# A change to a kernel

A Trainium2 kernel in raw Bass. Each change is traced through the code before it is run; then its result is given, and at the end why.

## The inputs

From the reference program:

~~~python
D_MODEL = 1024
BATCH = 1
SEQ = 256
DEPTH = 2
DEC_BATCH = 1
DEC_SEQ = 1024
PAST_LEN = 128
HEAD_DIM = 64
D_MIX = D_MODEL
D_DIL = 3 * D_MIX // 8
D_NA = D_MIX // 4
D_CONV = D_MIX - D_DIL - D_NA
N_DIL_HEADS = D_DIL // HEAD_DIM
N_NA_HEADS = D_NA // HEAD_DIM
D_IN = 3 * D_MIX
CONV_WIDTH = 3
DIL_BRANCHES = ((128, 1), (512, 4), (2048, 16))
DIL_BLOCK = 128
GRID_W = 64
NA_ROWS = 8
NA_COLS = 16
NA_COL_BLOCK = 16
NA_KEY_COLS = 32
ROPE_THETA = 10000.0
D_FF = -(-8 * D_MODEL // (3 * 256)) * 256
RMS_EPS = 1e-6
kernel_name = 'hybrid_bidir_conv_dilated_natten_encoder'
_drawn_inputs = setup_inputs
def setup_inputs(seed: int = 0) -> dict:
    key = jax.random.key(seed)
    ks = jax.random.split(key, 14)
    nrm = lambda k, shape, scale: jax.random.normal(k, shape, jnp.float32) * scale
    gain = lambda k: 1.0 + 0.05 * jax.random.normal(k, (DEPTH, D_MODEL), jnp.float32)
    return {
        'x_prompt': nrm(ks[0], (BATCH, SEQ, D_MODEL), 1.0),
        'x_sample': nrm(ks[1], (DEC_BATCH, DEC_SEQ, D_MODEL), 1.0),
        'g_pre_mix': gain(ks[2]),
        'w_in': nrm(ks[3], (DEPTH, D_MODEL, D_IN), D_MODEL ** -0.5),
        'conv_w': nrm(ks[4], (DEPTH, CONV_WIDTH, D_CONV), CONV_WIDTH ** -0.5),
        'rpb': nrm(ks[5], (DEPTH, N_NA_HEADS, 2 * NA_ROWS - 1, 2 * NA_COLS - 1), 0.2),
        'w_out': nrm(ks[6], (DEPTH, D_MIX, D_MODEL), D_MIX ** -0.5),
        'g_post_mix': gain(ks[7]),
        'g_pre_ffn': gain(ks[8]),
        'w_gate': nrm(ks[9], (DEPTH, D_MODEL, D_FF), D_MODEL ** -0.5),
        'w_up': nrm(ks[10], (DEPTH, D_MODEL, D_FF), D_MODEL ** -0.5),
        'w_down': nrm(ks[11], (DEPTH, D_FF, D_MODEL), D_FF ** -0.5),
        'g_post_ffn': gain(ks[12]),
    }
def setup_inputs(seed=0):
    import zlib
    import numpy as np
    out = dict(_drawn_inputs(seed))
    spreads = {}
    factors = {}
    for name, (base, spread) in spreads.items():
        noise = np.random.default_rng([zlib.crc32(name.encode()), seed]).standard_normal(out[name].shape)
        drawn = base * np.exp(spread * noise) if base else spread * noise
        out[name] = __import__('jax').numpy.asarray(drawn.astype(out[name].dtype))
    for name, factor in factors.items():
        out[name] = (out[name] * factor).astype(out[name].dtype)
    return out
~~~

## The kernel

This version passes the check below. Parts that the changes do not touch are left out, as marked.

~~~python
from contextlib import ExitStack
import numpy as np
import concourse.bass as bass
from concourse import mybir
F32 = mybir.dt.float32
F32R = mybir.dt.float32r
ALU = mybir.AluOpType
ACT = mybir.ActivationFunctionType
P = 128
DEPTH = 2
D = 1024
KT = D // P
S_SAMPLE, S_PROMPT = 1024, 256
T = S_SAMPLE + S_PROMPT
CHUNKS = ((0, 512), (512, 512), (1024, 256))
NCH = len(CHUNKS)
# ... lines 17 to 19 left out
D_IN = 3 * D
# ... lines 21 to 46 left out
SUM_BANK = 7
# ... lines 48 to 59 left out
class Numbered(dict):
    def __init__(self, keys):
        super().__init__()
        for key in keys:
            assert key not in self, key
            self[key] = len(self) + 1
        self.made = 0
    def step(self, key):
        self.made += 1
        assert self[key] == self.made, (key, self[key], self.made)
        return 1
# ... lines 71 to 80 left out
for L in range(DEPTH):
# ... lines 82 to 97 left out
SPLIT = Numbered(WEIGHTS)
# ... lines 99 to 109 left out
def gate_up(L, s, c=None):
# ... lines 111 to 116 left out
def last_stage(L):
    first = first_block(L + 1) if L + 1 < DEPTH else []
# ... lines 119 to 121 left out
def groups():
    order = first_block(0)
    for L in range(DEPTH):
# ... lines 125 to 136 left out
GROUP = Numbered(groups())
# ... lines 138 to 142 left out
YO_DONE = Numbered(OUT)
ACC_DONE = Numbered(DN)
FC = [(L, f, c) for L, kind, f, c in GU if kind == "u"]
GATES = [(L, f, c) for L, kind, f, c in GU if kind == "g"]
GATE, SIG, SGR = Numbered(GATES), Numbered(GATES), Numbered(GATES)
HID, HID_HI, HID_LO = Numbered(FC), Numbered(FC), Numbered(FC)
def drains():
    order = []
    for L in range(DEPTH):
# ... lines 152 to 156 left out
DRAIN = Numbered(drains())
ROPED = [g for g in DRAIN if g[1] in "kq" and g[2] in DIL]
SWAP, SINE, ROPE = Numbered(ROPED), Numbered(ROPED), Numbered(ROPED)
def splits():
    order = []
    for L in range(DEPTH):
# ... lines 163 to 168 left out
STACK_HI, STACK_LO = Numbered(splits()), Numbered(splits())
EVENTS = [(-1, "x", c) for c in range(NCH)]
for L in range(DEPTH):
    for ph in range(2):
        e = 2 * L + ph
        if e < 2 * DEPTH - 1:
            order = ("y0", "y1", "x0", "y2", "x1", "x2") if ph else ("y0", "x0", "y1", "y2", "x1", "x2")
# ... lines 176 to 182 stand in the diff
    return same[at - 1] if at else None
def between(first, second):
    order = []
    for item, n in first:
        order.append(item)
        for _ in range(n):
            order.append(second.pop(0))
# ... lines 190 to 194 left out
def squares():
    order = sum((eight(-1, "x", c) for c in range(NCH)), [])
    for L in range(DEPTH):
# ... lines 198 to 203 left out
        if L + 1 < DEPTH:
# ... lines 205 to 208 left out
SQUARE = Numbered(squares())
ON_VECTOR = [(2 * L + 1, "x", 0) for L in range(DEPTH - 1)]
ADD = Numbered([q for q in SQUARE if q[3] and q[:3] not in ON_VECTOR])
ADD_V = Numbered([q for q in SQUARE if q[3] and q[:3] in ON_VECTOR])
Z_STEPS = [q for q in SQUARE if q[1] == "x" and q[0] >= 0]
Z_LAST = [(2 * DEPTH - 1, "x", c, k) for c in range(NCH) for k in range(KT)]
Z_HALF = Numbered(Z_STEPS + Z_LAST)
Z = Numbered(Z_STEPS + Z_LAST)
XHI = Numbered([q for q in SQUARE if q[1] == "x"])
XLO = Numbered([q for q in SQUARE if q[1] == "x"])
TP_BASE = [0]
for nb in range(DEPTH * BLOCKS):
    TP_BASE.append(TP_BASE[-1] + quad_starts(units_of(nb % BLOCKS))[-1])
MIXED = Numbered([(L, c, n) for L in range(DEPTH) for c in range(NCH) for n in range(len(MIXED_PIECES))])
# ... lines 223 to 239 left out
def build(nc, xt, w_in, w_out, w_gate, w_up, w_down, gains, conv_w, rpb, tables, small, mixed,
          parked, out):
    with ExitStack() as ctx:
        at = [SCRATCH]
        def place(name, shape, dt=F32, offset=None):
            size = int(np.prod(shape[1:])) * 4
            if offset is None:
                offset, at[0] = at[0], at[0] + (size + 31) // 32 * 32
            assert offset + size <= TOP, (name, offset + size)
            return nc.alloc_sbuf_tensor_at(name, shape, dt, offset=offset)
        XH = [place(f"XH{c}", [P, KT, n], F32R) for c, (t0, n) in enumerate(CHUNKS)]
        x_at = at[0]
        XL = [place(f"XL{c}", [P, KT, n], F32R) for c, (t0, n) in enumerate(CHUNKS)]
        X = [place(f"X{c}", [P, KT, n], offset=x_at + KT * t0 * 4) for c, (t0, n) in enumerate(CHUNKS)]
        RS = place("RS", [P, T])
        w_at = at[0]
        at[0] += 5 * 8192
        EYE = place("EYE", [P, 2 * P + GRID_W])
# ... lines 258 to 264 stand in the diff
                [base + o for o in (91136, 57344, 65536, 73728, 32768)]
        WH = [place(f"WH{s}", [P, KT, P], F32R, offset=o) for s, o in enumerate(slots)]
        WL = [place(f"WL{s}", [P, KT, P], F32R, offset=o + 4096) for s, o in enumerate(slots)]
        RAW = [place(f"RAW{s}", [P, KT, P], offset=o + 4096) for s, o in enumerate(slots)]
        QS = [place(f"QS{h}", [P, T], F32R, offset=base + 5120 * h) for h in range(2)]
        KH = [place(f"KH{h}", [P, T], F32R, offset=base + 10240 + 5120 * h) for h in range(2)]
        KL = [place(f"KL{h}", [P, T], F32R, offset=base + 20480 + 5120 * h) for h in range(2)]
        V = place("V", [P, TILES, 2, P], F32R, offset=base + 30720)
        PR = place("PR", [P, 2, 1024], offset=base + 40960)
        pt = (w_at + 4 * 8192, base + 49152)
        PTH = [place(f"PTH{i}", [P, 2, 4, P], F32R, offset=o) for i, o in enumerate(pt)]
        PTL = [place(f"PTL{i}", [P, 2, 4, P], F32R, offset=o + 4096) for i, o in enumerate(pt)]
        TA = place("TA", [P, T + 4], offset=base + 57344)
        TB = place("TB", [P, T + 4], offset=base + 62496)
        TC = place("TC", [P, T + 4], offset=base + 67648)
        YB = place("YB", [P, T], offset=base + 72800)
        TAB = place("TAB", [P, 2 * T + 1920], offset=base + 77920)
        COS, SIN, LOG = TAB[:, 0:T], TAB[:, T:2 * T], TAB[:, 2 * T:]
        EB = place("EB", [P, 2, 14, GRID_W], offset=base + 77920)
        IB = place("IB", [P, 2, 10, GRID_W], offset=base + 85088)
        STAT = place("STAT", [P, 16], offset=base + 95840)
        NM, SM, RC, CW = STAT[:, 0:4], STAT[:, 4:8], STAT[:, 8:12], STAT[:, 12:15]
        OT = place("OT", [P, 2, HD], offset=base + 95904)
        YN = place("YN", [P, 2, P], offset=base + 96416)
        YO = [place(f"YO{c}", [P, KT, CHUNKS[c][1]], offset=base + o)
              for c, o in enumerate((0, 16384, 82944))]
        ACC = [place(f"ACC{c}", [P, KT, n], offset=base + KT * t0 * 4) for c, (t0, n) in enumerate(CHUNKS)]
        SQ = {k: place(f"SQ{k}", [P, 2, 512], offset=base + o) for k, o in (("y", 40960), ("x", 45056))}
        SS2 = place("SS2", [P, 256], offset=base + 81920)
        SS = {k: place(f"SS{k}", [P, 512], offset=base + o) for k, o in (("y", 49152), ("x", 51200))}
        RT = [place(f"RT{i}", [P, 512], offset=base + 53248 + 2048 * i) for i in range(2)]
        HH = [place(f"HH{t}", [P, T], F32R, offset=base + 57344 + 5120 * t) for t in range(2)]
        HL = [place(f"HL{t}", [P, T], F32R, offset=base + 67584 + 5120 * t) for t in range(2)]
        HF = [place(f"HF{t}", [P, T], offset=base + 67584 + 5120 * t) for t in range(2)]
        SG = place("SG", [P, T], offset=base + 77824)
        PS = ctx.enter_context(nc.psum_tensor("PS", [P, 8, 512], F32))
        def sem(name):
            return ctx.enter_context(nc.semaphore(name))
# ... lines 303 to 338 left out
        s_recip = sem("recip")
# ... lines 340 to 352 left out
        s_sig = sem("sig")
        s_sgr = sem("sgr")
        s_h = sem("h")
        s_hh = sem("hh")
        s_hl = sem("hl")
        s_acc = sem("acc")
        s_sq = sem("sq")
# ... lines 360 to 366 stand in the diff
        s_zh = sem("zh")
        s_z = sem("z")
        s_xh = sem("xh")
        s_xl = sem("xl")
        def final(unit):
            L, kind, i = unit
            return GROUP[(L, "d", i // 2, 2, KT - 1)] if kind == "d" else GROUP[unit + (2,)]
# ... lines 374 to 387 left out
        def span(c):
            return slice(CHUNKS[c][0], CHUNKS[c][0] + CHUNKS[c][1])
        block = ctx.enter_context(nc.Block())
        @block.sync
        def _(sp):
# ... lines 393 to 408 left out
            def chunk_of(flat, c):
                t0, n = CHUNKS[c]
# ... lines 411 to 421 left out
            def store(e, c):
                sp.wait_ge(s_z, Z[e, "x", c, KT - 1])
                dst = chunk_of(out if e == 2 * DEPTH - 1 else parked[e % 2], c)
# ... lines 425 to 430 left out
            def biases(L, j):
                sp.wait_ge(s_masked, NU * (BLOCKS * L + 3 + j))
                for half in range(2):
                    rows = slice(1, 15) if half == 0 else slice(0, 14)
                    for h in range(2):
                        sp.dma_start(EB[64 * half:64 * half + 64, h, :, :], rpb[L, 2 * j + h, :, rows, :]) \
# ... lines 437 to 451 left out
            for L in range(DEPTH):
# ... lines 453 to 470 left out
                for c, (t0, n) in enumerate(CHUNKS):
# ... lines 472 to 505 left out
                if L + 1 < DEPTH:
# ... lines 507 to 522 left out
            for c in range(NCH):
                sp.wait_ge(s_zst[c], 16 * 2 * DEPTH)
        @block.gpsimd
        def _(pool):
# ... lines 527 to 530 left out
                                        ALU.subtract).then_inc(s_lo, 1)
            def add(e, kind, c, k):
                if k == 0:
                    return
                n = CHUNKS[c][1]
                pool.wait_ge(s_sq, SQUARE[e, kind, c, k])
                if k > 1:
                    pool.wait_ge(s_add, ADD[e, kind, c, k - 1])
# ... lines 539 to 544 stand in the diff
                    .then_inc(s_sgr, SGR.step((L, f, c)))
            def gate_conv(L, j):
                for t0, n, o in CONV_PARTS:
                    pool.wait_ge(s_drained, DRAIN[L, "h", j, 2])
                    pool.wait_ge(s_edge, 3 * (3 * L + j + 1))
                    nc.gpsimd.tensor_tensor(TC[:, o:o + n], TA[:, t0:t0 + n], TB[:, t0:t0 + n],
                                            ALU.mult).then_inc(s_gated, 1)
            def convolved(L, j):
                for t0, n, o in CONV_PARTS:
                    pool.wait_ge(s_drained, DRAIN[L, "b", j, 2])
                    pool.wait_ge(s_tap, 3 * (3 * L + j + 1))
                    nc.gpsimd.tensor_tensor(TB[:, t0:t0 + n], TB[:, t0:t0 + n],
                                            TA[:, o - 1:o - 1 + n], ALU.mult).then_inc(s_convolved, 1)
            def mixed_low(L, c, m):
                b0, b1 = MIXED_PIECES[m]
                pool.wait_ge(s_mhi, MIXED[L, c, m])
                nc.gpsimd.tensor_tensor(XL[c][:, b0:b1, :], X[c][:, b0:b1, :],
                                        XH[c][:, b0:b1, :].bitcast(F32), ALU.subtract) \
# ... lines 563 to 571 stand in the diff
                for b in DIL:
                    if b:
                        low((L, "h", b))
                    low((L, "b", b))
                    low((L, "k", b + 1))
                    low((L, "q", b + 1))
                    gate_conv(L, b)
                    low((L, "v", b + 1))
# ... lines 580 to 585 left out
                for c, unit in ((0, 4), (1, 5), (2, None)):
                    for m in range(4):
                        mixed_low(L, c, m)
                    if unit:
                        low((L, "o", unit))
                low((L, "o", 6))
                low((L, "o", 7))
                e = 2 * L
# ... lines 594 to 599 stand in the diff
                            new += 1
                        if c == 1 and i == 7:
                            low((L, "g", 0))
# ... lines 603 to 613 stand in the diff
                    for f in (0, 1):
                        scaled_gate(L, f, c)
                for s in range(1, END):
                    for f in (2 * s, 2 * s + 1):
                        low((L, "g", f))
                        low((L, "u", f))
                    for c in range(NCH):
                        scaled_gate(L, 2 * s, c)
                    low((L, "d", 2 * s))
                    low((L, "d", 2 * s + 1))
                    for c in range(NCH):
                        scaled_gate(L, 2 * s + 1, c)
                f = 2 * END
                e = 2 * L + 1
                for i in (f, f + 1):
                    low((L, "g", i))
                    low((L, "u", i))
                scaled_gate(L, f, 0)
                scaled_gate(L, f + 1, 0)
                low((L, "d", f))
                low((L, "d", f + 1))
# ... lines 635 to 658 stand in the diff
                s = SLOT[unit]
                act.wait_ge(s_load[s], LOADED[unit])
                nc.scalar.activation(WH[s][:, :, :], RAW[s][:, :, :], ACT.Copy) \
                    .then_inc(s_hi, SPLIT.step(unit))
            def square(src, e, kind, c, k):
                n = CHUNKS[c][1]
                if k == 0:
                    before = earlier((e, kind, c))
                    if sums(e, kind, c) is SS2:
                        act.wait_ge(*added(KT - 1, e, kind, c - 1))
                    elif before:
                        act.wait_ge(s_sumd, SUMMED[before])
                    dst = sums(e, kind, c)[:, 0:n]
                else:
                    if k >= 3:
# ... lines 674 to 684 stand in the diff
                if kind == "y" and c == 2:
                    act.wait_ge(s_z, Z[e, "x", 0, KT - 1])
                dst = RT[c % 2][:, 0:n] if kind == "y" else RS[:, span(c)]
                nc.scalar.activation(dst, PS[:, SUM_BANK, 0:n], ACT.Copy) \
                    .then_inc(s_rstd, RSTD.step((e, kind, c)))
            def new_high(e, c, k):
                act.wait_ge(s_z, Z[e, "x", c, k])
                nc.scalar.activation(XH[c][:, k, :], stream(e)[c][:, k, :], ACT.Copy, scale=next_gain(e, k)) \
                    .then_inc(s_xh, XHI.step((e, "x", c, k)))
            def square_new(e, c, k):
                square(stream(e)[c][:, k, :], e, "x", c, k)
            def first_high(c, k):
                act.wait_ge(s_xin[k // 2 if c == 0 else 3 + c], 16)
                nc.scalar.activation(XH[c][:, k, :], ACC[c][:, k, :], ACT.Copy,
                                     scale=next_gain(-1, k)).then_inc(s_xh, XHI.step((-1, "x", c, k)))
            def swap(L, part, b, c):
# ... lines 701 to 703 left out
                ps = PS[:, bank_of(L, part, b, c), 0:CHUNKS[c][1]]
# ... lines 705 to 713 left out
            def split_k(L, b, c):
# ... lines 715 to 719 left out
                for h in range(2):
                    own = TB[64 * h:64 * h + 64, span(c)]
                    for half in (h, 1 - h):
                        ins = nc.scalar.activation(KH[h][64 * half:64 * half + 64, span(c)], own, ACT.Copy)
# ... lines 724 to 729 left out
            def split_v(nb, parts):
                for g in parts:
                    bank, a, n = VBANKS[g]
                    act.wait_ge(s_vt, 3 * nb + g + 1)
                    ps = PS[:, bank, 0:n * P].rearrange("p (t h d) -> p t h d", h=2, d=HD)
                    nc.scalar.activation(V[:, a:a + n, :, 0:HD], ps, ACT.Copy).then_inc(s_vh, 1)
            def attention(L, b, beside):
# ... lines 737 to 739 left out
                def exp(u):
                    i, h, k0, nkt = units[u]
                    act.wait_ge(s_masked, first + u + 1)
                    nc.scalar.activation(PR[:, u % 2, 0:nkt * P], PR[:, u % 2, 0:nkt * P], ACT.Exp,
                                         scale=-1.0, bias=NM[:, u % 4:u % 4 + 1],
                                         accum_out=SM[:, u % 4:u % 4 + 1]).then_inc(s_exped, 1)
                def o_low(u):
# ... lines 747 to 750 left out
                    nc.scalar.activation(OT[:, u % 2, :], PS[:, banks[u % 2], HD:P],
                                         ACT.Copy, scale=RC[:, u % 4:u % 4 + 1]).then_inc(s_o_tmp, 1)
                def y_block(i):
                    act.wait_ge(s_yt, TILES * nb + i + 1)
                    ps = PS[:, banks[1], 0:P]
                    if b == LAST:
                        c = min(i // 4, 2)
                        at = i * P - CHUNKS[c][0]
# ... lines 759 to 764 left out
                for u in range(NU + 2):
                    if u < NU:
                        for g, (a, n) in enumerate(quads(units[u][3])):
# ... lines 768 to 770 left out
                            nc.scalar.activation(
                                PTH[u % 2][:, g, 0:n, :].rearrange("p t q -> p (t q)"),
                                PS[:, 4 + g, 0:n * P], ACT.Copy).then_inc(s_pth, 1)
# ... lines 774 to 791 left out
            def out_drain(L, c, i):
                e, n = 2 * L, CHUNKS[c][1]
                ps = PS[:, OUT_BANK(c, i), 0:n]
# ... lines 795 to 801 left out
            def hidden_high(L, f, c):
                act.wait_ge(s_h, HID[L, f, c])
                nc.scalar.activation(HH[f % 2][:, span(c)], HF[f % 2][:, span(c)], ACT.Copy) \
                    .then_inc(s_hh, HID_HI.step((L, f, c)))
# ... lines 806 to 811 left out
            for k in range(KT):
                first_high(0, k)
                if k in (3, 5):
                    high((0, "q" if k == 3 else "v", 0))
            for c in (1, 2):
                for k in range(KT):
                    first_high(c, k)
# ... lines 819 to 827 stand in the diff
            high((0, "h", 0))
            for L in range(DEPTH):
                e = 2 * L - 1
# ... lines 831 to 837 stand in the diff
                split_k(L, 0, 0)
                split_q(L, 0, 0)
                swap(L, "k", 0, 2)
                swap(L, "q", 0, 2)
                for c in (1, 2):
                    split_k(L, 0, c)
                    split_q(L, 0, c)
# ... lines 845 to 884 left out
                    if b != LAST:
                        store_block(L, b)
                high((L, "o", 6))
                high((L, "o", 7))
                e = 2 * L
                for c in range(NCH):
                    new = squared = 0
# ... lines 892 to 898 stand in the diff
                            new += 1
                        for _ in range(SQUARE_PACE[i] if c == 1 else 0):
                            square_new(e, 0, squared)
                            squared += 1
# ... lines 903 to 916 stand in the diff
                    square_new(e, 1, k)
                hidden_high(L, 0, 0)
                silu(L, 1, 0)
# ... lines 920 to 933 stand in the diff
                    silu(L, f, 2)
                    hidden_high(L, f, 2)
                for s in range(1, END):
                    for f in (2 * s, 2 * s + 1):
                        high((L, "g", f))
                        high((L, "u", f))
                    for f in (2 * s, 2 * s + 1):
# ... lines 941 to 945 left out
                        for c in range(NCH):
                            hidden_high(L, f, c)
                f = 2 * END
                e = 2 * L + 1
                more_layers = L + 1 < DEPTH
# ... lines 951 to 953 left out
                silu(L, f, 0)
                hidden_high(L, f, 0)
                silu(L, f + 1, 0)
                high((L, "d", f))
                high((L, "d", f + 1))
                hidden_high(L, f + 1, 0)
                silu(L, f, 1)
# ... lines 961 to 967 stand in the diff
                silu(L, f + 1, 1)
                for k in range(2, 3) if more_layers else ():
                    new_high(e, 0, k)
                hidden_high(L, f + 1, 1)
                silu(L, f, 2)
                for k in range(KT):
                    square_acc(L, 1, k)
                    if more_layers and k in (1, 3, 5):
                        new_high(e, 0, 3 + k // 2)
                if more_layers:
# ... lines 978 to 984 stand in the diff
                hidden_high(L, f + 1, 2)
                if more_layers:
                    for k in range(KT):
# ... lines 988 to 994 stand in the diff
                    for k in range(4):
                        square_acc(L, 2, k)
                    new_high(e, 1, 4)
                    for k in range(4, KT):
# ... lines 999 to 1025 stand in the diff
                if k > 1:
                    dve.wait_ge(s_addv, ADD_V[e, kind, c, k - 1])
                nc.vector.tensor_tensor(SS[kind][:, 0:n], SS[kind][:, 0:n], SQ[kind][:, k % 2, 0:n],
                                        ALU.add).then_inc(s_addv, ADD_V.step((e, kind, c, k)))
            def step(e, c, k):
                Y = stream(e)[c]
                if k == 0:
                    dve.wait_ge(s_rstd, RSTD[e, "y", c])
                    dve.wait_ge(s_res[c], 16 * (e + 1))
                    if e % 2 == 0:
                        dve.wait_ge(s_yo, YO_DONE[e // 2, "o", KT - 1, c])
                if k < KT:
                    key, z = (e, "x", c, k), Y[:, k, :]
                    nc.vector.scalar_tensor_tensor(z, z, post_gain(e, k), RT[c % 2][:, 0:CHUNKS[c][1]],
                                                   ALU.mult, ALU.mult).then_inc(s_zh, Z_HALF.step(key))
                    dve.wait_ge(s_zh, Z_HALF[key])
                    nc.vector.tensor_tensor(z, z, X[c][:, k, :], ALU.add).then_inc(s_z, Z.step(key))
                if k and e < 2 * DEPTH - 1:
                    key = (e, "x", c, k - 1)
                    dve.wait_ge(s_xh, XHI[key])
                    nc.vector.scalar_tensor_tensor(XL[c][:, k - 1, :], Y[:, k - 1, :], next_gain(e, k - 1),
                                                   XH[c][:, k - 1, :].bitcast(F32), ALU.mult,
                                                   ALU.subtract).then_inc(s_xl, XLO.step(key))
# ... lines 1049 to 1055 left out
            def norm_tables(L, c):
                if c == 0:
                    dve.wait_ge(s_tab, 16 * (L + 1))
                dve.wait_ge(s_rstd, RSTD[2 * L - 1, "x", c])
# ... lines 1060 to 1062 left out
            def drain(L, part, b, c):
# ... lines 1064 to 1079 left out
                ps = PS[:, bank_of(*key), 0:CHUNKS[c][1]]
# ... lines 1081 to 1086 left out
            def rope(L, part, b, c):
# ... lines 1088 to 1099 left out
                nc.vector.tensor_tensor(Z, Z, turned, ALU.add).then_inc(s_rope, ROPE.step(key))
            def low_k(L, b, c):
                dve.wait_ge(s_stack_hi, STACK_HI[L, "k", b, c])
                for h in range(2):
                    own = slice(64 * h, 64 * h + 64)
                    for half in (h, 1 - h):
                        ins = nc.vector.tensor_tensor(KL[h][64 * half:64 * half + 64, span(c)],
# ... lines 1107 to 1116 left out
            def split_v(nb):
                for g, (bank, a, n) in enumerate(VBANKS):
                    dve.wait_ge(s_vh, 3 * nb + g + 1)
                    ps = PS[:, bank, 0:n * P].rearrange("p (t h d) -> p t h d", h=2, d=HD)
                    nc.vector.tensor_tensor(V[:, a:a + n, :, HD:P], ps, V[:, a:a + n, :, 0:HD].bitcast(F32),
                                            ALU.subtract).then_inc(s_vl, 1)
            def attention(L, b, table, beside=None):
# ... lines 1124 to 1126 left out
                def mask(u):
# ... lines 1128 to 1132 left out
                    ps = PS[:, 2 * (u % 2):2 * (u % 2) + 2, :].rearrange("p b n -> p (b n)")
                    nc.vector.tensor_tensor_reduce(PR[:, u % 2, 0:nkt * P], ps[:, 0:nkt * P],
                                                   table(i, h, nkt), -1.0, 3e38, ALU.add, ALU.min,
                                                   NM[:, u % 4:u % 4 + 1]).then_inc(s_masked, 1)
                def normalise(u):
# ... lines 1138 to 1141 left out
                    nc.vector.scalar_tensor_tensor(YN[:, i % 2, h * HD:h * HD + HD],
                                                   PS[:, banks[u % 2], 0:HD],
                                                   RC[:, u % 4:u % 4 + 1], OT[:, u % 2, :],
                                                   ALU.mult, ALU.add).then_inc(s_y, 1)
                def y_low(i):
                    c = min(i // 4, 2)
                    at = i * P - CHUNKS[c][0]
                    dve.wait_ge(s_yb, TILES * nb + i + 1)
                    nc.vector.tensor_tensor(XL[c][:, LAST, at:at + P], PS[:, banks[1], 0:P],
# ... lines 1151 to 1155 left out
                for u in range(NU + 2):
                    if beside is not None:
                        beside(u)
                    if u < NU:
                        for g, (a, n) in enumerate(quads(units[u][3])):
                            dve.wait_ge(s_pth, tp + starts[u] + g + 1)
                            high = PTH[u % 2][:, g, 0:n, :].rearrange("p t q -> p (t q)")
                            nc.vector.tensor_tensor(
                                PTL[u % 2][:, g, 0:n, :].rearrange("p t q -> p (t q)"),
                                PS[:, 4 + g, 0:n * P], high.bitcast(F32), ALU.subtract) \
# ... lines 1166 to 1168 left out
                    if u < NU:
                        dve.wait_ge(s_exped, first + u + 1)
                        nc.vector.reciprocal(RC[:, u % 4:u % 4 + 1], SM[:, u % 4:u % 4 + 1]) \
# ... lines 1172 to 1185 left out
            def gate(L, f, c):
                dve.wait_ge(s_group, GROUP[L, "g", f, c])
                nc.vector.tensor_tensor(SG[:, span(c)], PS[:, bank_of(L, "g", f, c), 0:CHUNKS[c][1]],
                                        RS[:, span(c)], ALU.mult).then_inc(s_gate, GATE.step((L, f, c)))
            def hidden(L, f, c):
                dve.wait_ge(s_group, GROUP[L, "u", f, c])
                dve.wait_ge(s_sgr, SGR[L, f, c])
                nc.vector.tensor_tensor(HF[f % 2][:, span(c)], PS[:, bank_of(L, "u", f, c), 0:CHUNKS[c][1]],
# ... lines 1194 to 1198 left out
            def accumulate(L, s, c, k):
# ... lines 1200 to 1203 left out
                ps = PS[:, bank_of(*key), 0:CHUNKS[c][1]]
                if s == 0:
                    ins = nc.vector.tensor_copy(ACC[c][:, k, :], ps)
                else:
                    ins = nc.vector.tensor_tensor(ACC[c][:, k, :], ACC[c][:, k, :], ps, ALU.add)
                ins.then_inc(s_acc, ACC_DONE.step(key))
            nc.vector.memset(EPSC[:, :], EPS).then_inc(s_eps, 1)
# ... lines 1211 to 1217 stand in the diff
                    if c == 2:
                        low_k(L, 0, 0)
                        low_q(L, 0, 0)
                    norm_tables(L, c)
# ... lines 1222 to 1229 stand in the diff
                    low_k(L, 0, c)
                    low_q(L, 0, c)
                for b in range(BLOCKS):
                    if b and b in DIL:
                        drain(L, "k", b, 0)
                        rope(L, "k", b, 0)
                        drain(L, "k", b, 1)
# ... lines 1237 to 1254 left out
                    if b in DIL:
                        for c in range(NCH):
                            drain(L, "c", b, c)
                        def convolution(u):
# ... lines 1259 to 1269 left out
                            if u in (11, 13):
                                tap = {11: 0, 13: 2}[u]
                                dve.wait_ge(s_tap, 3 * (3 * L + b) + (1 if tap == 0 else 2))
                                nc.vector.scalar_tensor_tensor(TA[:, 0:T + 1], TC[:, tap:tap + T + 1],
                                                               CW[:, tap:tap + 1], TA[:, 0:T + 1],
                                                               ALU.mult, ALU.add).then_inc(s_tap, 1)
# ... lines 1276 to 1278 left out
                    else:
# ... lines 1280 to 1296 left out
                        nc.vector.tensor_tensor(e3, e3, cmask.unsqueeze(1).to_broadcast([P, 28, GRID_W]),
                                                ALU.add).then_inc(s_biased, 1)
                        dve.wait_ge(s_biased, done + 1)
                        nc.vector.tensor_copy(IB[:, :, :, :], EB[:, :, 2:12, :]).then_inc(s_biased, 1)
                        dve.wait_ge(s_biased, done + 2)
                        nc.vector.memset(IB[0:64, :, 8:10, :], MASKED).then_inc(s_biased, 1)
                        nc.vector.memset(IB[64:128, :, 0:1, :], MASKED).then_inc(s_biased, 1)
                        nc.vector.memset(IB[64:128, :, 9:10, :], MASKED).then_inc(s_biased, 1)
# ... lines 1305 to 1331 stand in the diff
                    gate(L, f, 2)
                    hidden(L, f, 2)
                for c in range(NCH):
                    for k in range(KT):
                        accumulate(L, 0, c, k)
                for s in range(1, END):
                    for f in (2 * s, 2 * s + 1):
# ... lines 1339 to 1346 left out
                e = 2 * L + 1
                more_layers = L + 1 < DEPTH
                gate(L, f, 0)
                hidden(L, f, 0)
                gate(L, f + 1, 0)
                hidden(L, f + 1, 0)
                gate(L, f, 1)
# ... lines 1354 to 1360 stand in the diff
                step(e, 0, 2)
                hidden(L, f + 1, 1)
                gate(L, f, 2)
                for k in range(KT):
                    accumulate(L, END, 1, k)
                    if k in (1, 3, 5):
# ... lines 1367 to 1373 stand in the diff
                if more_layers:
                    for k in range(1, KT):
# ... lines 1376 to 1383 stand in the diff
                    for k in range(4, KT):
                        accumulate(L, END, 2, k)
                    for k in range(5, KT + 1):
                        step(e, 1, k)
                else:
                    for k in range(4):
                        step(e, 1, k)
                    for k in range(KT):
# ... lines 1392 to 1401 stand in the diff
                    dve.wait_ge(s_rstd, RSTD[e, "x", 0])
        @block.tensor
        def _(pe):
            def products(out, wh, wl, xh, xl, first, last):
                nc.tensor.matmul(out, wh, xh, start=first, stop=False)
                nc.tensor.matmul(out, wh, xl, start=False, stop=False)
                return nc.tensor.matmul(out, wl, xh, start=False, stop=last)
            def tiles(key, ts, order=tuple(range(KT))):
                c, s = key[3], SLOT[key[:3]]
                out = PS[:, bank_of(*key), 0:CHUNKS[c][1]]
# ... lines 1412 to 1427 left out
            def sum_squares(e, kind, c):
                pe.wait_ge(*added(KT - 1, e, kind, c))
                if SUMMED[e, kind, c] > 1:
                    pe.wait_ge(s_rstd, SUMMED[e, kind, c] - 1)
                for j in range(CHUNKS[c][1] // P):
                    last = nc.tensor.matmul(PS[:, SUM_BANK, j:j + 1], sums(e, kind, c)[:, j * P:(j + 1) * P],
                                            ones[:, 0:1], start=True, stop=True)
                last.then_inc(s_sumd, SUMMED.step((e, kind, c)))
            def spread(e, kind, c):
                pe.wait_ge(s_inverted, INVERTED[e, kind, c])
                for j in range(CHUNKS[c][1] // P):
                    last = nc.tensor.transpose(PS[:, SUM_BANK, j * P:(j + 1) * P],
                                               RI[:, j:j + 1].to_broadcast([P, P]), ident)
                last.then_inc(s_spread, SPREAD.step((e, kind, c)))
# ... lines 1442 to 1478 left out
            def turn_v(nb):
                for g, (bank, a, n) in enumerate(VBANKS):
                    if g == 2:
                        pe.wait_ge(s_vl, 3 * nb + 1)
                    for j in range(n):
                        t = a + j
                        last = nc.tensor.transpose(PS[:, bank, j * P:(j + 1) * P],
                                                   YB[:, t * P:(t + 1) * P], ident)
                    last.then_inc(s_vt, 1)
            def attention(L, b, beside=None):
# ... lines 1489 to 1491 left out
                def scores(u):
# ... lines 1493 to 1496 left out
                    for a, n in quads(nkt):
                        keys = slice((k0 + a) * P, (k0 + a + n) * P)
                        bank = PS[:, 2 * (u % 2) + a // 4, 0:n * P]
# ... lines 1500 to 1502 left out
                def turn(u):
# ... lines 1504 to 1507 left out
                    for g, (a, n) in enumerate(quads(nkt)):
                        for j in range(n):
                            last = nc.tensor.transpose(
                                PS[:, 4 + g, j * P:(j + 1) * P],
                                PR[:, u % 2, (a + j) * P:(a + j + 1) * P], ident)
                        last.then_inc(s_tp, 1)
                def values(u):
# ... lines 1515 to 1523 left out
                    o = PS[:, banks[u % 2], 0:P]
# ... lines 1525 to 1532 left out
                def turn_y(i):
                    pe.wait_ge(s_y, first + 2 * i + 2)
                    nc.tensor.transpose(PS[:, banks[1], 0:P], YN[:, i % 2, :], ident).then_inc(s_yt, 1)
# ... lines 1536 to 1584 left out
            def down_groups(L, s, c, event=None):
                t0, n = CHUNKS[c]
                pe.wait_ge(s_lo, SPLIT[L, "d", 2 * s + 1])
                pe.wait_ge(s_hl, HID_LO[L, 2 * s + 1, c])
                for k in range(KT):
# ... lines 1590 to 1595 left out
                    for t in range(2):
                        w = SLOT[L, "d", 2 * s + t]
                        last = products(PS[:, bank_of(*key), 0:n], WH[w][:, k, :], WL[w][:, k, :],
# ... lines 1599 to 1603 left out
            for L in range(DEPTH):
# ... lines 1605 to 1623 left out
                for b in range(BLOCKS):
# ... lines 1625 to 1627 left out
                    if b in DIL:
                        conv_first(L, b)
                        def convolution(u, half):
# ... lines 1631 to 1634 left out
                            if u % 2 == 0 and half == 0:
# ... lines 1636 to 1638 left out
                            t = 4 * (u % 2) + 2 * half
# ... lines 1640 to 1673 left out
                if L + 1 < DEPTH:
# ... lines 1675 to 1686 left out
def bank_of(L, kind, i, c, k=0):
    if kind in "kqv" or kind == "c":
        n = 9 + c if kind == "c" else 3 * c + "kqv".index(kind) if i == 0 else 3 * "kqv".index(kind) + c
        return n % 7 if i == 0 else n % 6
    if kind in "hb":
# ... lines 1692 to 1697 left out
def kernel(x_prompt, x_sample, g_pre_mix, w_in, conv_w, rpb, w_out, g_post_mix,
# ... lines 1699 to 1704 left out
    xt = np.concatenate([xt[:, :, t0:t0 + n].reshape(P, KT * n) for t0, n in CHUNKS], 1)
    def units(w):
        w = np.asarray(w)
        n = w.shape[2] // P
        return w.reshape(DEPTH, KT, P, n, P).transpose(0, 3, 2, 1, 4).reshape(DEPTH, n, P, KT * P)
    gains = np.stack([np.asarray(g) for g in (g_pre_mix, g_post_mix, g_pre_ffn, g_post_ffn)], 1)
    gains = gains.reshape(DEPTH * 4 * KT, P).T
    taps = np.asarray(conv_w).reshape(DEPTH, 3, D_CONV // P, P).transpose(0, 2, 3, 1)
# ... lines 1713 to 1716 left out
    arrays = {"xt": xt, "w_in": units(w_in), "w_out": units(w_out), "w_gate": units(w_gate),
              "w_up": units(w_up), "w_down": np.asarray(w_down).reshape(DEPTH, FT, P, D),
# ... lines 1719 to 1722 left out
    parked = [nc.dram_tensor(f"parked{i}", [P, KT * T], F32, kind="Internal").ap() for i in range(2)]
# ... lines 1724 to 1727 left out
    y = np.concatenate([y[:, KT * t0:KT * (t0 + n)].reshape(P, KT, n) for t0, n in CHUNKS], 2)
    y = np.ascontiguousarray(y.transpose(2, 1, 0).reshape(T, D))
    return y[S_SAMPLE:][None], y[:S_SAMPLE][None]
~~~

## The check

Each version is built for the chip and then run in the instruction-level simulator with its race detector on. The run must end, and the outputs must be finite and agree with the reference within bounds. A version can fail by a data race, a semaphore race, a deadlock, NaN or inf, wrong values, a read of memory that it has not written, or a refusal by the build. The simulator fills memory that was never written with NaN and refuses most reads of bytes that still belong to an earlier tile. The race detector takes semaphore waits and drains, with what follows from them, as order. Queue order serves between TensorE's matmuls and transposes, except in the row-tile case below; on another engine it does not order a compute instruction's write after an earlier compute instruction's read, whatever the distance. It also counts as data races, when nothing orders them, two engines on one PSUM bank and 32-partition quadrant, reads included; two matmuls from different row tiles of one tiling mode into one bank and quadrant; and two Pool instructions in which different Q7 cores both read or both write the same 16 partitions, the cores being counted from each operand's start partition. A wait on an engine's compute instruction covers its earlier compute instructions. Most reads of SBUF or PSUM bytes last written under another tensor's name are refused, padding included.

## Change 1, to the kernel above

~~~diff
--- before.py
+++ after.py
@@ -176,7 +176,7 @@
             EVENTS += [(e, k[0], int(k[1])) for k in order]
         else:
             EVENTS += [(e, "y", c) for c in range(NCH)]
-SUMMED, ROOTED, INVERTED, SPREAD, RSTD = (Numbered(EVENTS) for _ in range(5))
+SUMMED, MEANT, INVERTED, SPREAD, RSTD = (Numbered(EVENTS) for _ in range(5))
 def earlier(event):
     same = [ev for ev in EVENTS if ev[1] == event[1]]
     at = same.index(event)
@@ -258,7 +258,8 @@
         ident, ones, cmask = EYE[:, 0:P], EYE[:, P:2 * P], EYE[:, 2 * P:]
         G = place("G", [P, DEPTH * 4 * KT])
         EPSC = place("EPSC", [P, 1])
-        RQ = place("RQ", [P, 4])
+        TINY = place("TINY", [P, 8])
+        RQ, HALF = TINY[:, 0:4], TINY[:, 4:8]
         RI = place("RI", [P, 4])
         base = at[0]
         slots = [w_at + 8192 * s for s in range(5)] + \
@@ -360,7 +361,8 @@
         s_add = sem("add")
         s_addv = sem("addv")
         s_sumd = sem("sumd")
-        s_rooted = sem("rooted")
+        s_meant = sem("meant")
+        s_half = sem("half")
         s_inverted = sem("inverted")
         s_spread = sem("spread")
         s_rstd = sem("rstd")
@@ -539,6 +541,11 @@
                 into = sums(e, kind, c)[:, 0:n]
                 nc.gpsimd.tensor_tensor(into, into, SQ[kind][:, k % 2, 0:n], ALU.add) \
                     .then_inc(s_add, ADD.step((e, kind, c, k)))
+            def invert(e, kind, c):
+                nj = CHUNKS[c][1] // P
+                pool.wait_ge(s_meant, MEANT[e, kind, c])
+                nc.gpsimd.tensor_tensor(RI[:, 0:nj], RQ[:, 0:nj], HALF[:, 0:nj], ALU.pow) \
+                    .then_inc(s_inverted, INVERTED.step((e, kind, c)))
             def scaled_gate(L, f, c):
                 pool.wait_ge(s_sig, SIG[L, f, c])
                 nc.gpsimd.tensor_tensor(SG[:, span(c)], SG[:, span(c)], RS[:, span(c)], ALU.mult) \
@@ -563,9 +570,12 @@
                     .then_inc(s_mlo, 1)
             for part in "kqv":
                 low((0, part, 0))
+            nc.gpsimd.memset(HALF[:, :], -0.5).then_inc(s_half, 1)
+            pool.wait_ge(s_half, 1)
             for c in range(NCH):
                 for k in range(KT):
                     add(-1, "x", c, k)
+                invert(-1, "x", c)
             low((0, "c", 0))
             low((0, "h", 0))
             for L in range(DEPTH):
@@ -594,6 +604,10 @@
                 for c in range(NCH):
                     new = 0
                     for i in range(KT):
+                        if (c, i) in ((1, 1), (2, 3)):
+                            invert(e, "y", c - 1)
+                        if (c, i) == (2, 1):
+                            invert(e, "x", 0)
                         add(e, "y", c, i)
                         for _ in range(SQUARE_PACE[i] if c == 1 else 0):
                             add(e, "x", 0, new)
@@ -603,11 +617,14 @@
                         if c == 2 and i in (4, 5, 6):
                             low((L,) + {4: ("u", 0), 5: ("g", 1), 6: ("u", 1)}[i])
                 scaled_gate(L, 0, 0)
+                invert(e, "y", 2)
                 for k in range(KT):
                     add(e, "x", 1, k)
                 scaled_gate(L, 1, 0)
+                invert(e, "x", 1)
                 for k in range(KT):
                     add(e, "x", 2, k)
+                invert(e, "x", 2)
                 low((L, "d", 0))
                 low((L, "d", 1))
                 for c in (1, 2):
@@ -635,24 +652,30 @@
                 scaled_gate(L, f, 1)
                 for k in range(KT):
                     add(e, "y", 0, k)
+                invert(e, "y", 0)
                 scaled_gate(L, f + 1, 1)
                 scaled_gate(L, f, 2)
                 for k in range(KT):
                     add(e, "y", 1, k)
                 if L + 1 < DEPTH:
                     low((L + 1, "k", 0))
+                invert(e, "y", 1)
+                if L + 1 < DEPTH:
                     scaled_gate(L, f + 1, 2)
                     low((L + 1, "q", 0))
                     low((L + 1, "v", 0))
+                    invert(e, "x", 0)
                     for kind, c in (("y", 2), ("x", 1), ("x", 2)):
                         for k in range(KT):
                             add(e, kind, c, k)
+                        invert(e, kind, c)
                     low((L + 1, "c", 0))
                     low((L + 1, "h", 0))
                 else:
                     scaled_gate(L, f + 1, 2)
                     for k in range(KT):
                         add(e, "y", 2, k)
+                    invert(e, "y", 2)
         @block.scalar
         def _(act):
             def high(unit):
@@ -674,11 +697,11 @@
                         act.wait_ge(*added(k - 2, e, kind, c))
                     dst = SQ[kind][:, k % 2, 0:n]
                 nc.scalar.activation(dst, src, ACT.Square).then_inc(s_sq, SQUARE.step((e, kind, c, k)))
-            def root(e, kind, c):
+            def mean(e, kind, c):
                 act.wait_ge(s_sumd, SUMMED[e, kind, c])
                 nj = CHUNKS[c][1] // P
-                nc.scalar.activation(RQ[:, 0:nj], PS[:, SUM_BANK, 0:nj], ACT.Sqrt, scale=1.0 / D,
-                                     bias=EPSC[:, 0:1]).then_inc(s_rooted, ROOTED.step((e, kind, c)))
+                nc.scalar.activation(RQ[:, 0:nj], PS[:, SUM_BANK, 0:nj], ACT.Identity, scale=1.0 / D,
+                                     bias=EPSC[:, 0:1]).then_inc(s_meant, MEANT.step((e, kind, c)))
             def keep(e, kind, c):
                 n = CHUNKS[c][1]
                 act.wait_ge(s_spread, SPREAD[e, kind, c])
@@ -819,9 +842,9 @@
                 for k in range(KT):
                     square(ACC[c - 1][:, k, :], -1, "x", c - 1, k)
                 if c == 1:
-                    root(-1, "x", 0)
+                    mean(-1, "x", 0)
             keep(-1, "x", 0)
-            root(-1, "x", 1)
+            mean(-1, "x", 1)
             for k in range(KT):
                 square(ACC[2][:, k, :], -1, "x", 2, k)
             high((0, "c", 0))
@@ -831,7 +854,7 @@
                 swap(L, "k", 0, 0)
                 swap(L, "q", 0, 0)
                 keep(e, "x", 1)
-                root(e, "x", 2)
+                mean(e, "x", 2)
                 swap(L, "k", 0, 1)
                 swap(L, "q", 0, 1)
                 keep(e, "x", 2)
@@ -892,7 +915,7 @@
                     for i in range(KT):
                         out_drain(L, c, i)
                         if (c, i) in ((1, 0), (2, 2)):
-                            root(e, "y", c - 1)
+                            mean(e, "y", c - 1)
                             keep(e, "y", c - 1)
                         for _ in range(HIGH_PACE[c][i] if c else 0):
                             new_high(e, c - 1, new)
@@ -903,14 +926,14 @@
                         if c == 1 and i == 7:
                             high((L, "g", 0))
                         if (c, i) == (2, 0):
-                            root(e, "x", 0)
+                            mean(e, "x", 0)
                             keep(e, "x", 0)
                         if c == 2 and i in (4, 5, 6):
                             high((L,) + {4: ("u", 0), 5: ("g", 1), 6: ("u", 1)}[i])
                 for k in range(new, KT):
                     new_high(e, 1, k)
                 silu(L, 0, 0)
-                root(e, "y", 2)
+                mean(e, "y", 2)
                 keep(e, "y", 2)
                 for k in range(KT):
                     new_high(e, 2, k)
@@ -920,14 +943,14 @@
                 hidden_high(L, 1, 0)
                 for k in range(KT):
                     square_new(e, 2, k)
-                root(e, "x", 1)
+                mean(e, "x", 1)
                 keep(e, "x", 1)
                 silu(L, 0, 1)
                 high((L, "d", 0))
                 high((L, "d", 1))
                 hidden_high(L, 0, 1)
                 silu(L, 1, 1)
-                root(e, "x", 2)
+                mean(e, "x", 2)
                 keep(e, "x", 2)
                 hidden_high(L, 1, 1)
                 for f in (0, 1):
@@ -961,7 +984,7 @@
                 for k in range(KT):
                     square_acc(L, 0, k)
                 hidden_high(L, f, 1)
-                root(e, "y", 0)
+                mean(e, "y", 0)
                 keep(e, "y", 0)
                 for k in range(2) if more_layers else ():
                     new_high(e, 0, k)
@@ -978,7 +1001,7 @@
                     high((L + 1, "k", 0))
                 hidden_high(L, f, 2)
                 silu(L, f + 1, 2)
-                root(e, "y", 1)
+                mean(e, "y", 1)
                 for k in (6, 7) if more_layers else ():
                     new_high(e, 0, k)
                 keep(e, "y", 1)
@@ -988,7 +1011,7 @@
                         square_new(e, 0, k)
                     high((L + 1, "q", 0))
                     high((L + 1, "v", 0))
-                    root(e, "x", 0)
+                    mean(e, "x", 0)
                     for k in range(4):
                         new_high(e, 1, k)
                     keep(e, "x", 0)
@@ -999,27 +1022,23 @@
                         square_acc(L, 2, k)
                     for k in range(5, KT):
                         new_high(e, 1, k)
-                    root(e, "y", 2)
+                    mean(e, "y", 2)
                     keep(e, "y", 2)
                     for k in range(KT):
                         new_high(e, 2, k)
                         square_new(e, 1, k)
                     for k in range(KT):
                         square_new(e, 2, k)
-                    root(e, "x", 1)
+                    mean(e, "x", 1)
                     high((L + 1, "c", 0))
                     high((L + 1, "h", 0))
                 else:
                     for k in range(KT):
                         square_acc(L, 2, k)
-                    root(e, "y", 2)
+                    mean(e, "y", 2)
                     keep(e, "y", 2)
         @block.vector
         def _(dve):
-            def recip(e, kind, c):
-                nj = CHUNKS[c][1] // P
-                dve.wait_ge(s_rooted, ROOTED[e, kind, c])
-                nc.vector.reciprocal(RI[:, 0:nj], RQ[:, 0:nj]).then_inc(s_inverted, INVERTED.step((e, kind, c)))
             def add_square(e, kind, c, k):
                 n = CHUNKS[c][1]
                 dve.wait_ge(s_sq, SQUARE[e, kind, c, k])
@@ -1211,7 +1230,6 @@
             dve.wait_ge(s_gains, 16)
             for c in range(NCH):
                 first_low(c)
-            recip(-1, "x", 0)
             for L in range(DEPTH):
                 e = 2 * L - 1
                 for c in range(NCH):
@@ -1222,8 +1240,6 @@
                     drain(L, "k", 0, c)
                     drain(L, "q", 0, c)
                     drain(L, "v", 0, c)
-                    if c < 2:
-                        recip(e, "x", c + 1)
                     rope(L, "k", 0, c)
                     rope(L, "q", 0, c)
                 for c in (1, 2):
@@ -1305,27 +1321,21 @@
                         dve.wait_ge(s_biased, done + 5)
                         attention(L, b, na_table)
                 e = 2 * L
-                recip(e, "y", 0)
                 for k in range(KT + 1):
                     step(e, 0, k)
-                recip(e, "x", 0)
-                recip(e, "y", 1)
                 for k in range(KT + 1):
                     step(e, 1, k)
                 dve.wait_ge(s_rstd, RSTD[e, "x", 0])
                 gate(L, 0, 0)
-                recip(e, "y", 2)
                 for k in range(KT + 1):
                     step(e, 2, k)
                 hidden(L, 0, 0)
                 gate(L, 1, 0)
                 hidden(L, 1, 0)
-                recip(e, "x", 1)
                 dve.wait_ge(s_rstd, RSTD[e, "x", 1])
                 gate(L, 0, 1)
                 hidden(L, 0, 1)
                 gate(L, 1, 1)
-                recip(e, "x", 2)
                 hidden(L, 1, 1)
                 dve.wait_ge(s_rstd, RSTD[e, "x", 2])
                 for f in (0, 1):
@@ -1354,7 +1364,6 @@
                 for k in range(KT):
                     accumulate(L, END, 0, k)
                 hidden(L, f, 1)
-                recip(e, "y", 0)
                 for k in range(2):
                     step(e, 0, k)
                 gate(L, f + 1, 1)
@@ -1367,7 +1376,6 @@
                         step(e, 0, 3 + k // 2)
                 hidden(L, f, 2)
                 gate(L, f + 1, 2)
-                recip(e, "y", 1)
                 for k in range(6, KT + 1):
                     step(e, 0, k)
                 hidden(L, f + 1, 2)
@@ -1376,8 +1384,6 @@
                         add_square(e, "x", 0, k)
                     for k in range(4):
                         step(e, 1, k)
-                        if k == 0:
-                            recip(e, "x", 0)
                     for k in range(4):
                         accumulate(L, END, 2, k)
                     step(e, 1, 4)
@@ -1392,10 +1398,6 @@
                         accumulate(L, END, 2, k)
                     for k in range(4, KT + 1):
                         step(e, 1, k)
-                        if k == 6:
-                            recip(e, "y", 2)
-                if more_layers:
-                    recip(e, "y", 2)
                 for k in range(KT + 1):
                     step(e, 2, k)
                 if more_layers:
~~~

### Trace

1. The diff, in order.
- `ROOTED` becomes `MEANT`.
- `RQ` becomes columns 0:4 of `TINY [P, 8]`, and `HALF` is columns 4:8.
- `s_rooted` becomes `s_meant`; `s_half` is new.
- Pool gains `invert`: wait `s_meant`, then `RI = RQ pow HALF`, then increment `s_inverted`.
- Pool sets `HALF` to -0.5 and gains invert calls: after each initial chunk, inside the `out` loop, after the y2, x1 and x2 adds of the even event, and among the adds of the odd event.
- ACT: `root` (Sqrt) becomes `mean` (Identity, same scale and bias), at the same places.
- DVE: `recip` and all its calls go, each with its wait on `s_rooted`.

2. Does the space move? `RQ` took (16 + 31) // 32 * 32 = 32 bytes; `TINY` takes 8 * 4 = 32. So `RI` and `base` stay. Both views carry the name `TINY`, so no renamed bytes are read. `HALF` is filled by `memset(HALF[:, :], -0.5).then_inc(s_half, 1)`, and `pool.wait_ge(s_half, 1)` precedes the first invert. Closed.

3. Operands of the new instruction. `RI`, `RQ` and `HALF` are fp32 SBUF slices of equal shape, nj = 4 for chunks 0 and 1, and 2 for chunk 2. The sums in PSUM are read only by ACT in `mean`, so Pool touches no PSUM. Whether a Pool tensor_tensor takes `ALU.pow` the Trainium skill does not say; that stays a small open doubt. The arithmetic is (sum/D + eps)^-0.5, the quantity that root and reciprocal gave.

4. Can `mean` overwrite `RQ` while Pool still reads it? `mean(n)` waits `s_sumd` at n. On PE, `sum_squares` for n waits `s_rstd` at n - 1; that `keep` waited `s_spread`, which followed `pe.wait_ge(s_inverted, ...)`. So Pool's invert n - 1 is complete. The same chain puts PE's read of `RI` for n - 1 before Pool's write for n. No race on `RQ` or `RI`.

5. Does `INVERTED.step` meet its assertion? EVENTS for an even e run y0, x0, y1, y2, x1, x2. Pool issues y0 at (1,1), x0 at (2,1), y1 at (2,3), then y2, x1, x2. For e = 1 the order is y0, y1, x0, y2, x1, x2, and Pool issues y0, y1, x0 and then the loop y2, x1, x2. For e = 3 it is y0, y1, y2. The numbering holds.

6. The new cost is that Pool now blocks in its queue on ACT's `mean` too, while ACT blocks on Pool's adds: `square` for k >= 3 has `act.wait_ge(*added(k - 2, e, kind, c))`. Does any invert stand before an add that ACT needs before it issues the matching `mean`?
Start-up, e = -1: ACT squares chunk 0, runs `mean(-1,"x",0)`, and squares chunk 1 only after it. Pool does adds 0, invert x0, adds 1. ACT then runs `keep` x0, `mean` x1 and the squares of chunk 2; Pool's invert x1 has its value before the chunk 2 adds. This part makes progress. Pool's `low((0,"c",0))` now sits behind invert x2; whether PE wants that weight before `sum_squares` x2 lies in left-out lines.

7. The loop of e = 0. At (1,0) ACT does `mean` y0 and `keep` y0; Pool reaches invert y0 at (1,1), ahead of `add(e,"y",1,1)`. All y0 adds came in c = 0. The value of `SQUARE_PACE[0]` is not printed; it matters only if Pool must add x0 squares at (1,0). At (2,0) `mean` x0 meets invert at (2,1); at (2,2) `mean` y1 meets invert at (2,3), after the adds that the earlier squares need. No cycle is shown here.

8. After the loop, e = 0. Pool's order is:
`scaled_gate(L, 0, 0)`, `invert(e, "y", 2)`, adds x1 for k = 1..7, `scaled_gate(L, 1, 0)`, `invert(e, "x", 1)`, then adds x2.
ACT's order is:
`mean` y2, `keep` y2, new_high of chunk 2, `square_new(e, 1, k)`, hidden_high, silu, `hidden_high(L, 1, 0)`, then `for k in range(KT): square_new(e, 2, k)`, and only then `mean(e, "x", 1)`.
By hand: y2 passes, as its `mean` precedes everything else named. The x1 squares and adds alternate, k = 3 waiting add 1, up to k = 7 waiting add 5; Pool ends with add 7. Pool then passes the gate and stops at `pool.wait_ge(s_meant, MEANT[0, "x", 1])`.
ACT goes on to the x2 squares. k = 0 waits at most for the last x1 add or an earlier sum, neither of which needs invert x1. k = 1 writes slot 1, k = 2 writes slot 0. k = 3 has `act.wait_ge(*added(1, 0, "x", 2))`. That add is on Pool, behind the blocked invert x1.

9. Could that wait be met another way? `ON_VECTOR` holds only (1, "x", 0), so the add of (0, "x", 2, 1) is numbered in `ADD` and issued by Pool's `add`. `ADD.step` forces the number to follow issue order, so every x1 add has a smaller number and cannot satisfy it. `s_meant` for x1 comes only from the `mean` placed after the eight squares. ACT and Pool each execute their queue in order (strict FIFO for ScalarE in the Trainium skill's TensorE page), and a blocked wait holds what follows. So ACT waits for Pool's x2 add 1, and Pool waits for ACT's x1 mean: a cycle on every schedule.
Before the change the reciprocal was on DVE, so Pool reached the x2 adds without waiting for the x1 root.

10. The odd event repeats it: Pool's loop `("y", 2), ("x", 1), ("x", 2)` inverts x1 before the x2 adds, while ACT squares all of chunk 2 before `mean(e, "x", 1)`. Same cycle, later. The last layer has only y events: each `mean` there follows its own adds, and the y1 squares come after `mean` y0.

11. Weighing: storage, ordering of `RQ` and `RI`, and the event numbering close. The open doubts are `ALU.pow` on Pool, which would be a refusal, and the unseen PE order at start-up, which would also be a hang. The cycle at e = 0, x1 against x2, does not depend on timing. The forecast is a deadlock.

Verdict before the run: it deadlocks (chance of passing: 3 in 100).

### Result

The version deadlocked.

~~~text
DeadlockException: Deadlock detected!
simulate(): machine quiescent with 51 timeline(s) still parked — deadlock:
  core 0 I-17843: parked on SemWait { wait: SyncWait { sync_type: semaphore, id: 182, ant_name: Some("inverted"), wait_mode: sem_ge_imm, wait_value: Some(8), wait_reg: None }, receive_overhead_ns: 29 }
  core 0 I-257: 
~~~

## Trying a fix

Steps 8 and 9 found this cycle: `inverted` waiting for 8 is `INVERTED[0, "x", 1]`, after three start-up events and y0, x0, y1, y2. Step 10 names the odd twin. The message is cut after its second timeline's name.

~~~diff
--- before.py
+++ after.py
@@ -622,8 +622,7 @@
                     add(e, "x", 1, k)
                 scaled_gate(L, 1, 0)
-                invert(e, "x", 1)
                 for k in range(KT):
                     add(e, "x", 2, k)
-                invert(e, "x", 2)
+                invert(e, "x", 1)
                 low((L, "d", 0))
                 low((L, "d", 1))
@@ -631,4 +630,6 @@
                     for f in (0, 1):
                         scaled_gate(L, f, c)
+                    if c == 1:
+                        invert(e, "x", 2)
                 for s in range(1, END):
                     for f in (2 * s, 2 * s + 1):
@@ -669,5 +670,8 @@
                         for k in range(KT):
                             add(e, kind, c, k)
-                        invert(e, kind, c)
+                        if kind == "y":
+                            invert(e, kind, c)
+                    invert(e, "x", 1)
+                    invert(e, "x", 2)
                     low((L + 1, "c", 0))
                     low((L + 1, "h", 0))
~~~

Pool now finishes the x2 adds before `invert` x1. A hidden second cycle is cut too: ACT's even `mean` x2 follows `hidden_high(L, 0, 1)`, which needs `scaled_gate(L, 0, 1)`, so `invert` x2 now follows chunk 1's gates. Those gates need only `silu` calls issued before that `mean`. The `INVERTED` order stays. Left-out PE order, likely unchanged, and the values from `ALU.pow` are the remaining risks; both look small. Chance of passing: 86 in 100.

The patched version passed the check.

The run confirms that the patch ends the deadlock with `ALU.pow` kept on Pool; the patched version was not run on a chip. It cures the fault. Pool's x1 inversion now also waits for x2's last adds, and the even x2 inversion for chunk 1's two gates. Neither edit was tested alone. Part of PE's order stands in left-out lines, so the trace and the patch could not check it.

## Why change 1 failed

The rule that decides the case: a blocked wait holds everything behind it in its queue, so an increment needed to release it must not depend on work queued there. It comes from the code's waits and from the Trainium skill's PSUM page, which makes ScalarE and GpSimdE queues strict FIFO; a chip would hang too. Before the change `recip` was on Vector, so Pool reached the x2 adds without waiting for the x1 root, and chunk 1's gates without waiting for the x2 root. The second cycle, read from the code and not run alone, follows the same rule.

The trace in hindsight. The forecast of a deadlock was right, and steps 8 and 9 decided it.

One false phrase, step 10: "The last layer has only y events" holds for e = 3 alone; e = 2, also in the last layer, has x0, x1 and x2.

The trace missed the second cycle, x2's `mean` behind `hidden_high(L, 0, 1)`, which the patched version lacks, as it lacks step 10's odd-event cycle.

The parked value likely settles step 6's doubt about PE's start-up order, since the seven earlier events had been inverted; the pass settles it. Step 3's doubt about `ALU.pow` on Pool is settled by the patched version, which keeps it. Steps 6 and 7 leaned on left-out lines and said so.

To carry over. When an operation moves to another engine's in-order queue, check for each new wait that the awaited engine can reach its increment without anything queued behind that wait, and continue past the first cycle found.
